# A change to a kernel

A Trainium2 kernel in raw Bass. Each change is traced through the code before it is run; then its result is given, and at the end why.

## The inputs

From the reference program:

~~~python
D_MODEL = 1024
BATCH = 1
SEQ = 256
DEPTH = 1
D_MIX = D_MODEL
ATTN_HEAD_DIM = 64
ATTN_HEADS = (D_MIX // 2) // ATTN_HEAD_DIM
ATTN_WIDTH = ATTN_HEADS * ATTN_HEAD_DIM
DILATED_PATTERNS = ((128, 1), (512, 4), (2048, 16))
ALIBI_MAX_BIAS = 8.0
HGRN_KEY_DIM = 128
HGRN_VAL_DIM = 128
HGRN_HEADS = (D_MIX - ATTN_WIDTH) // HGRN_VAL_DIM
HGRN_WIDTH = HGRN_HEADS * HGRN_VAL_DIM
HGRN_FDIM = HGRN_HEADS * HGRN_KEY_DIM
HGRN_CHUNK = 64
IN_SPLITS = (ATTN_WIDTH, ATTN_WIDTH, ATTN_WIDTH, HGRN_FDIM, HGRN_FDIM, HGRN_FDIM, HGRN_WIDTH, HGRN_WIDTH)
D_IN = 3 * ATTN_WIDTH + 3 * HGRN_FDIM + 2 * HGRN_WIDTH
N_EXPERTS = 16
CAPACITY_FACTOR = 2
D_FF_EXPERT = D_MODEL
NORM_EPS = 1e-6
NEG_INF = -1e30
HEAD_DIM = 64
D_RWKV = D_MODEL // 2
RWKV_HEADS = D_RWKV // HEAD_DIM
DECAY_LORA = 64
ICL_LORA = 64
GATE_LORA = 128
RWKV_GN_EPS = 64e-5
D_MOBA = D_MODEL // 2
MOBA_HEADS = D_MOBA // HEAD_DIM
MOBA_BLOCK = 256
MOBA_TOPK = 3
MOBA_Q_CHUNK = 32
D_SSM = D_MODEL // 2
def setup_inputs(seed=0):
    out = dict(first_inputs(seed))
    for name, value in second_inputs(seed + 1).items():
        if name != "x":
            out[name + "_2"] = value
    return out
def setup_inputs(seed=0):
    import zlib
    import numpy as np
    out = dict(_drawn_inputs(seed))
    spreads = {}
    factors = {'attn_q_norm_w': 5.498,
     'attn_k_norm_w': 5.786,
     'hgrn_lb_fwd': 4.572,
     'hgrn_lb_bwd': 6.532,
     'hgrn_out_norm_w': 3.288,
     'norm2_w': 2.838,
     'rwkv_w2_2': 5.016,
     'rwkv_a0_2': 8.0,
     'rwkv_k_k_2': 37.032,
     'rwkv_k_a_2': 5.346,
     'rwkv_ln_w_2': 34.56,
     'rwkv_ln_b_2': 64.0,
     'ssm_a_re_2': 200.0,
     'ssm_glu_b_2': 58.331,
     'gate_b_2': 4.498,
     'router_group_b_2': 19.154,
     'router_expert_b_2': 17.732,
     'ln2_b_2': 2.735,
     'ssm_a_im_2': 53.736,
     'ssm_b_re_2': 57.872,
     'ssm_b_im_2': 64.0,
     'ssm_c_re_2': 64.0,
     'ssm_c_im_2': 64.0,
     'ssm_log_dt_2': 46.176}
    for name, (base, spread) in spreads.items():
        noise = np.random.default_rng([zlib.crc32(name.encode()), seed]).standard_normal(out[name].shape)
        drawn = base * np.exp(spread * noise) if base else spread * noise
        out[name] = jnp.asarray(drawn.astype(out[name].dtype))
    for name, factor in factors.items():
        out[name] = (out[name] * factor).astype(out[name].dtype)
    return out
~~~

## The kernel

This version passes the check below. Parts that the changes do not touch are left out, as marked.

~~~python
from contextlib import ExitStack
import numpy as np
import concourse.bass as bass
from concourse import mybir
F32 = mybir.dt.float32
ALU = mybir.AluOpType
ACT = mybir.ActivationFunctionType
AXX = mybir.AxisListType.X
P = 128
SEQ = 256
NT = SEQ // P
DM = 1024
KD = DM // P
# ... lines 14 to 26 left out
DEEPNORM_ALPHA = 2 ** 0.25
# ... lines 28 to 31 left out
def shape_constants():
    parts, at = [], {}
    def put(name, a):
        a = np.asarray(a, np.float32).reshape(P, -1)
        at[name] = (sum(x.shape[1] for x in parts), a.shape[1])
        parts.append(a)
    i = np.arange(P)
    put("ident", np.eye(P))
# ... lines 40 to 69 left out
    return np.ascontiguousarray(np.concatenate(parts, 1)), at
COLUMN_VECTORS = [("norm1_w", 8), ("norm2_w", 8), ("norm2_w_by_four", 8), ("q_w", 1), ("k_w", 1), ("lb", 16), ("mu_lora", 2),
                  ("a_re", ST), ("a_im", ST), ("log_dt", ST), ("ssm_d", 4), ("glu_b", 8), ("gate_b", 24)]
LATE_VECTORS = [("ln1_w", 8), ("ln1_b", 8), ("ln1_w_by_eight", 8), ("ln1_b_by_eight", 8)]
ROW_VECTORS = [("out_norm_w", 128), ("router_b", 36), ("mu", 1536), ("w0", HW), ("a0", HW), ("k_k", HW),
               ("k_a", HW), ("r_k", HW), ("gn_w", HW), ("gn_b", HW), ("ln1_w", DM), ("ln1_b", DM),
               ("ln2_w", DM), ("ln2_b", DM)]
SHARED = {
    "l1_rows1": ("l1_sd", 2),
# ... lines 79 to 106 left out
    "r2_picks": ("rw_lora", 1), "r2_done": ("rw_pre", 2), "m2_equal": ("rw_decay", 1),
# ... lines 108 to 114 left out
class Stage:
    def __init__(self, tensor=None, vector=None, scalar=None, gpsimd=None, sync=None, done=None, held=(),
                 mag=None, v=None, y=None, parts=None):
        self.parts = parts
        self.tensor, self.vector, self.scalar, self.gpsimd, self.sync = tensor, vector, scalar, gpsimd, sync
        self.done, self.held, self.mag, self.v, self.y = done, held, mag, v, y
def in_parts(tensor, vector, scalar, **other):
# ... lines 122 to 126 left out
    return Stage(tensor=whole(tensor), vector=whole(vector), scalar=whole(scalar),
                 parts=(tensor, vector, scalar), **other)
# ... lines 129 to 164 left out
def along(ap, extra, where):
    dims = [list(x) for x in ap.ap]
    dims.insert(where, [0, extra])
    return bass.AP(tensor=ap.tensor, offset=ap.offset, ap=dims)
def two_blocks(nc, D, const_at, stop=99):
# ... lines 170 to 172 left out
    def inc(name):
        while name in shared:
            name = shared[name][0]
        if name not in sems:
            sems[name] = ctx.enter_context(nc.semaphore(name))
        return sems[name]
    def count(name, n):
        base, first = 0, name
        while name in shared:
            base += shared[name][1]
            name = shared[name][0]
        return inc(first), n + base
    with ctx:
# ... lines 186 to 214 left out
        def row_source(first, last):
            a, b = row_at[first][0], sum(row_at[last])
            return bass.AP(tensor=D["rows"].tensor, offset=a, ap=[[0, P], [1, b - a]])
# ... lines 218 to 226 left out
        ident = const("ident")
        places2 = ctx.enter_context(nc.sbuf_tensor("places2", [1, TRIPLES + 2], mybir.dt.int32))
        x_sb = cols.take("x", NT * DM).rearrange("p (t d) -> p t d", t=NT)
        def bank(b, n=512):
            return psum[:, b, 0:n]
# ... lines 232 to 289 left out
        def load_inputs(sp):
            sp.dma_start(x_sb, D["x"].rearrange("(t p) d -> p t d", p=P)).then_inc(inc("x_loaded"), 16)
# ... lines 292 to 300 left out
        def norm_turned(tag, src, out, weight, scratch, ones, diagonal, spread):
# ... lines 302 to 313 left out
            def tensor(pe):
                pe.wait_ge(*count("first_loaded", 32))
                pe.wait_ge(*count("x_loaded", 16))
                for j in range(KD // 2):
                    for k in (2 * j, 2 * j + 1):
                        for t in range(NT):
                            mm = pe.transpose(bank(j)[:, (k % 2) * SEQ + t * P:(k % 2) * SEQ + (t + 1) * P],
                                              src[:, t, k * P:(k + 1) * P], ident)
# ... lines 322 to 324 left out
            def vector(dve):
                step = vchain(dve)
# ... lines 327 to 333 left out
                for t in range(NT):
                    dve.tensor_scalar(diagonal[:, t * P:(t + 1) * P], ident, rs[:, t:t + 1], None, ALU.mult)\
# ... lines 336 to 344 left out
            return Stage(tensor=tensor, vector=vector, scalar=scalar)
        the_chain = {}
        def vchain(dve):
            if "v" not in the_chain:
                the_chain["v"] = Chain(dve, "vector_step")
            return the_chain["v"]
# ... lines 351 to 409 left out
        norm1 = norm_turned("n1", x_sb, hT, vec["norm1_w"], scratch, cols.take("n1_ones", P), cols.take("n1_diagonal", SEQ),
# ... lines 411 to 416 left out
        def attention_by_pairs(tag, src, inputs_done, out, mask, norm, qkT=None, banks_free=(), out_banks=(7, 7), second_free=()):
# ... lines 418 to 436 left out
            def prepare(dve):
                step = vchain(dve)
# ... lines 439 to 444 left out
                for t in range(NT):
                    v = qk[:, t].rearrange("p (h d) -> p h d", d=HD)
                    last = dve.tensor_tensor(v, v, along(sd[:, 16 * t:16 * t + 16], HD, 2), ALU.mult)
# ... lines 448 to 461 left out
            def tensor(pe):
# ... lines 463 to 467 left out
                for j in range(4):
                    for c in (2 * j, 2 * j + 1):
                        for t in range(NT):
                            mm = pe.transpose(bank(4 + j)[:, (c % 2) * SEQ + t * P:(c % 2) * SEQ + (t + 1) * P],
                                              src[:, t, c * P:(c + 1) * P], ident)
# ... lines 473 to 485 left out
                def turn(h):
# ... lines 487 to 491 left out
                    for t in range(NT):
                        for k in range(NT):
                            mm = pe.transpose(bank(turned_banks[h % 2])[:, k * SEQ + t * P:k * SEQ + (t + 1) * P],
                                              sc[h % 4][:, t, k * P:(k + 1) * P], ident)
                    mm.then_inc(inc(tag + "_probs_turned"), 1)
                def weigh(p):
                    pe.wait_ge(*count(tag + "_probsT", 2 * p + 2))
                    if norm and p:
                        pe.wait_ge(*count(tag + "_out", p))
                    for k in range(NT):
                        for e in range(2):
                            h = 2 * p + e
                            mm = pe.matmul(weighed(p)[64 * e:64 * e + 64], src[:, k, 2 * HW + h * HD:2 * HW + (h + 1) * HD],
                                           pT[h % 4][:, k], start=(k == 0), stop=(k == NT - 1))
                    mm.then_inc(inc(tag + "_weighed"), 1)
# ... lines 507 to 512 left out
                for p in range(PAIRS):
# ... lines 514 to 519 left out
                    weigh(p)
# ... lines 521 to 524 left out
            def softmax(dve):
                step = vchain(dve)
# ... lines 527 to 537 left out
                def divide(h):
                    dve.wait_ge(*count(tag + "_exp", h + 1))
                    step(dve.reciprocal(rden[:, 2 * h:2 * h + 2], den[:, 2 * h:2 * h + 2]))
                    dve.tensor_tensor(sc[h % 4], sc[h % 4], along(rden[:, 2 * h:2 * h + 2], SEQ, 2), ALU.mult)\
# ... lines 542 to 629 left out
        def hgrn():
# ... lines 631 to 716 left out
            def bounds(dve):
                step = vchain(dve)
# ... lines 719 to 729 left out
            def gates(dve):
                step = vchain(dve)
# ... lines 732 to 753 left out
            def levels(dve):
                step = vchain(dve)
                dve.wait_ge(*count("const_loaded", 32))
                for l in range(7):
                    n = 1 << l
                    for half, number in halves(l):
# ... lines 760 to 766 left out
                        for arr, lower, upper in ((q2, t_b[:, :, 1], t_f[:, :, 0]), (k2, t_f[:, :, 1], t_b[:, :, 0])):
                            for u, other in ((0, lower), (1, upper)):
                                v = arr[:, u, 512 * half:512 * half + 512].rearrange("p (j u i) -> p j u i", u=2, i=n)[:, :, u]
                                last = dve.tensor_tensor(v, v, along(other, n, 2), ALU.mult)
# ... lines 771 to 774 left out
                step(dve.tensor_tensor(lowv, banks(0, 3)[:, 0:LOW * 256].rearrange("p (l e t) -> p l e t", l=LOW, e=8),
                                       along(siblings, 8, 2), ALU.mult))
# ... lines 777 to 780 left out
            def spots(dve):
                step = vchain(dve)
# ... lines 783 to 786 left out
                for r, s, c in at:
                    last = dve.tensor_tensor(score[r, :, s, c:c + 32], score[r, :, s, c:c + 32], along(eye[r], GH, 1), ALU.mult)
# ... lines 789 to 792 left out
            def rows(dve):
                step = vchain(dve)
                dve.wait_ge(*count("hg_o_copied", 1))
                o_heads = o_sb.rearrange("p t (h v) -> p (t h) v", v=P)
                sq = score.rearrange("p h s t -> p (h s t)")[:, 0:1024]
                step(dve.tensor_tensor(sq.rearrange("p (t c) -> p t c", t=NT), o_sb, o_sb, ALU.mult))
                yield
                step(dve.tensor_reduce(ms, sq.rearrange("p (h v) -> p h v", v=P), AXX, ALU.add))
                dve.tensor_scalar(ms, ms, 1.0 / P, RMS_EPS, ALU.mult, ALU.add).then_inc(inc("hg_ms"), 1)
                yield
                dve.wait_ge(*count("hg_sd", 1))
                step(dve.reciprocal(sd, sd))
                step(dve.tensor_tensor(o_heads, o_heads, along(sd, P, 2), ALU.mult))
                yield
                step(dve.tensor_tensor(o_heads, o_heads, along(row["out_norm_w"], 8, 1), ALU.mult))
                yield
                for sem, n in proj2.done:
                    dve.wait_ge(*count(sem, n))
                step(dve.tensor_tensor(o_sb, o_sb, g_in, ALU.mult))
                yield
                dve.wait_ge(*count("hg_gate", 1))
                dve.tensor_tensor(o_sb, o_sb, sig.rearrange("p (t c) -> p t c", t=NT), ALU.mult).then_inc(inc("hg_rows"), 1)
                yield
                for j in range(2):
                    dve.wait_ge(*count("hg_turned", j + 1))
                    dve.tensor_copy(mixT[:, 4 + 2 * j:6 + 2 * j], bank(2 + j).rearrange("p (e s) -> p e s", e=2))\
                       .then_inc(inc("hg_out"), 1)
                    yield
# ... lines 821 to 848 left out
            def products(pe):
# ... lines 850 to 861 left out
                for j in range(2):
                    for c in (2 * j, 2 * j + 1):
                        for t in range(NT):
                            mm = pe.transpose(bank(2 + j)[:, (c % 2) * SEQ + t * P:(c % 2) * SEQ + (t + 1) * P],
                                              o_sb[:, t, c * P:(c + 1) * P], ident)
                    mm.then_inc(inc("hg_turned"), 1)
                    yield
            return Stage(tensor=project_gates, parts=((level_products, products), (bounds, gates, levels, spots, rows),
# ... lines 870 to 888 left out
        def out_and_route():
# ... lines 890 to 926 left out
            def tensor(pe):
                def turn(t, half):
# ... lines 929 to 931 left out
                    for j in range(4):
                        mm = pe.transpose(turned[2 * t + half][:, j * P:(j + 1) * P],
                                          x_sb[:, t, (4 * half + j) * P:(4 * half + j + 1) * P], ident)
# ... lines 935 to 957 left out
                for t in range(NT):
                    mm = pe.transpose(bank(1)[0:E1, t * P:(t + 1) * P], aff[:, t], ident)
                mm.then_inc(inc("r_aff_turned"), 1)
                pe.wait_ge(*count("r_slots", 1))
                for t in range(NT):
                    mm = pe.transpose(bank(6)[:, t * E1:(t + 1) * E1], place[0:E1, t * P:(t + 1) * P], ident[0:E1, 0:E1])
# ... lines 964 to 985 left out
            def turn_gated(pe, n):
# ... lines 987 to 990 left out
                for g in range(2):
                    for t in range(NT):
                        c = (2 * (n % 2) + g) * P
                        mm = pe.transpose(bank((5, 6, 7, 5)[n])[:, g * SEQ + t * P:g * SEQ + (t + 1) * P], src[:, t, c:c + P], ident)
# ... lines 995 to 999 left out
            def scalar(act):
                def square(n, t, c):
                    act.activation(h2[:, t, c], x_sb[:, t, c], ACT.Square, scale=DM ** -0.5, accum_out=squares[:, n:n + 1])\
                       .then_inc(inc("n2_squares"), 1)
                    act.wait_ge(*count("n2_squares", n + 1))
                def rows(t):
                    act.activation(h2[:, t].rearrange("p (h j q) -> p h q j", h=2, j=4),
                                   x_sb[:, t].rearrange("p (h q j) -> p h q j", h=2, j=4), ACT.Copy,
                                   scale=rs[:, t:t + 1]).then_inc(inc("n2_rows"), 1)
# ... lines 1009 to 1019 left out
                rows(0)
                rows(1)
            def weights_first(dve):
                dve.wait_ge(*count("router_loaded", 16))
                dve.tensor_tensor(wr, wr, along(vec["norm2_w"], E1, 2), ALU.mult).then_inc(inc("r_weighted"), 1)
            def vector(dve):
                step = vchain(dve)
                def add_out(t, c):
                    dve.wait_ge(*count("o1_product", 2 * t + c + 1))
                    part = x_sb[:, t, 512 * c:512 * (c + 1)]
# ... lines 1030 to 1057 left out
                dve.tensor_tensor(aff, aff, along(total, E1, 2), ALU.mult).then_inc(inc("r_aff"), 1)
# ... lines 1059 to 1070 left out
                numbers = along(const("slots"), NT, 1)
                for e0, e1 in ((0, FIRST), (FIRST, E1)):
                    c4 = by_tile[:, :, e0 * CAP:e1 * CAP].rearrange("p t (e c) -> p t e c", c=CAP)
                    dve.tensor_tensor(c4, along(slots3[:, :, e0:e1], CAP, 3), along(numbers, e1 - e0, 2), ALU.is_equal)\
                       .then_inc(inc("r_chosen"), 1)
                for half in range(2):
                    dve.wait_ge(*count("r_gathered", half + 1))
                    dve.tensor_tensor(xin[:, 0:FIRST, 4 * half:4 * half + 4].rearrange("p e k c -> p k e c"),
                                      bank(2 + half).rearrange("p (k e c) -> p k e c", k=4, c=CAP),
                                      along(along(vec["norm2_w_by_four"][:, 4 * half:4 * half + 4], FIRST, 2), CAP, 3), ALU.mult)\
                       .then_inc(inc("r_xin"), 1)
            def gate(dve):
                dve.wait_ge(*count("r_gathered", 2 + KD))
                dve.tensor_tensor(gated.rearrange("p (a c) -> p a c", c=CAP), chosen.rearrange("p (a c) -> p a c", c=CAP),
                                  along(aff.rearrange("p t e -> p (t e)"), CAP, 2), ALU.mult).then_inc(inc("r_gated"), 1)
            def gpsimd(pool):
# ... lines 1087 to 1090 left out
                for h in range(2):
                    for e in range(2):
                        c = slice(CAP * e, CAP * e + CAP)
                        last = pool.tensor_tensor(o[:, :, 1 - h, c], i[:, :, h, c], along(w[:, :, h, e], CAP, 2), ALU.mult)
                last.then_inc(inc("r_gated_crossed"), 1)
            return Stage(tensor=tensor, vector=vector, scalar=scalar, gpsimd=gpsimd,
                         parts=(gather_other, take_other, turn_gated, copy_gated, gate, project_first, weights_first))
        routing = out_and_route()
        def experts1():
# ... lines 1100 to 1103 left out
            gather_other, take_other, turn_gated, copy_gated, gate_all = routing.parts[0:5]
# ... lines 1105 to 1126 left out
            def tensor(pe):
# ... lines 1128 to 1138 left out
                for e in range(E1):
# ... lines 1140 to 1164 left out
                    for c in range(4):
                        for r in (slice(0, 64), slice(64, 128)):
                            mm = pe.matmul(turned_ps[r, 64 * c:64 * c + 64], by_four[r, c], ident[r, r], start=True, stop=True)
# ... lines 1168 to 1205 left out
            def vector(dve):
                for e in range(E1):
# ... lines 1208 to 1216 left out
                    if e % 4 == 3:
                        dve.wait_ge(*count("e1_down", e + 1))
                        dve.tensor_copy(y_sb[:, 512:1024], y_ps[:, 512:1024]).then_inc(inc("e1_y1"), 1)
                        for j in range(4):
                            dve.wait_ge(*count("e1_combined", e - 3 + j + 1))
                            part = x_sb[:, j % 2, 512 * (j // 2):512 * (j // 2) + 512]
                            dve.tensor_tensor(part, part, bank(5 + j % 2), ALU.add).then_inc(inc("e1_added"), 1)
            return Stage(tensor=tensor, vector=vector, scalar=scalar, sync=sync,
# ... lines 1225 to 1227 left out
        def ssm_setup():
# ... lines 1229 to 1242 left out
            def vector(dve):
                step = vchain(dve)
# ... lines 1245 to 1286 left out
            return Stage(vector=vector, scalar=scalar, mag=v["mag"], v=v)
        ssm_par = ssm_setup()
        def ssm_tables():
# ... lines 1290 to 1295 left out
            def gpsimd(pool):
# ... lines 1297 to 1305 left out
                cre, cim = (along(v[n], 32, 2) for n in ("cre", "cim"))
# ... lines 1307 to 1318 left out
                for m in range(8):
                    n = 1 << m
                    for a in range(0, n, 64):
                        w = min(n, 64)
                        ec, es = along(v["en_c"], w, 2), along(v["en_s"], w, 2)
# ... lines 1324 to 1338 left out
            return Stage(gpsimd=gpsimd, scalar=scalar)
# ... lines 1340 to 1357 left out
        def turn_x1():
            def tensor(pe):
                for j in range(KD // 2):
                    pe.wait_ge(*count("e1_added", E1 - 2 + 2 * (j // 2)))
                    for k in (2 * j, 2 * j + 1):
                        for t in range(NT):
                            mm = pe.transpose(bank(j)[:, (k % 2) * SEQ + t * P:(k % 2) * SEQ + (t + 1) * P],
                                              x_sb[:, t, k * P:(k + 1) * P], ident)
# ... lines 1366 to 1378 left out
            return Stage(tensor=tensor, vector=vector, scalar=scalar, done=copied)
# ... lines 1380 to 1389 left out
        def ssm():
# ... lines 1391 to 1399 left out
            def tensor(pe):
# ... lines 1401 to 1403 left out
                for r, src in enumerate((bb_re, bb_im)):
                    for q in range(4):
                        mm = pe.transpose(bank(r)[:, q * P:(q + 1) * P], src[:, q * P:(q + 1) * P], ident)
# ... lines 1407 to 1409 left out
                def drive(s):
                    if s >= 2:
                        pe.wait_ge(*count("ssm_rotated", s - 1))
                    for r in range(2):
                        for i in range(2):
                            tile = 2 * s + i
                            rows = slice(32 * (tile % 4), 32 * (tile % 4) + 32)
                            mm = pe.matmul(bank(2 * (s % 2) + i)[:, r * SEQ:(r + 1) * SEQ], bT[rows, r, tile // 4],
                                           uT[rows, tile // 4], start=True, stop=True)
# ... lines 1419 to 1439 left out
            def vector(dve):
                step = vchain(dve)
# ... lines 1442 to 1499 left out
            return Stage(vector=vector, scalar=scalar, gpsimd=gpsimd, y=yT, parts=(tensor, None, None))
# ... lines 1501 to 1505 left out
        def glu_gate():
# ... lines 1507 to 1520 left out
            return Stage(vector=vector, scalar=scalar)
# ... lines 1522 to 1537 left out
        def rwkv():
# ... lines 1539 to 1628 left out
            def tensor(pe):
# ... lines 1630 to 1655 left out
                for j in range(8):
# ... lines 1657 to 1659 left out
                    for q in (2 * half, 2 * half + 1):
                        for t in range(NT):
                            mm = pe.transpose(bank(2 + j % 4)[:, (q % 2) * SEQ + t * P:(q % 2) * SEQ + (t + 1) * P],
                                              src[:, t, q * P:(q + 1) * P], ident)
# ... lines 1664 to 1765 left out
                for j in range(2):
                    for q in (2 * j, 2 * j + 1):
                        for t in range(NT):
                            mm = pe.transpose(bank(j)[:, (q % 2) * SEQ + t * P:(q % 2) * SEQ + (t + 1) * P],
                                              y_sb[:, t, q * P:(q + 1) * P], ident)
# ... lines 1771 to 1773 left out
            def vector(dve):
                step = vchain(dve)
                TT, mul, add, sub = dve.tensor_tensor, ALU.mult, ALU.add, ALU.subtract
                two = lambda a: along(a, NT, 1)
# ... lines 1778 to 1814 left out
                step(TT(kh, kh, along(sd, HD, 2), mul))
# ... lines 1816 to 1833 left out
                for j in range(10):
                    dve.wait_ge(*count("rw_products", j + 1))
                    b = bank(j % 6)
                    if j < 8:
                        out, t, par = (mB, mK)[j // 4], j // 2 % 2, j % 2
                        ins = TT(out[:, t, 4 * par:4 * par + 4], b.rearrange("p (g s) -> p g s", g=4), along(both, 4, 1), mul)
                    else:
                        par = j - 8
                        for t in range(NT):
                            ins = TT(L[:, t, 4 * par:4 * par + 4], b[:, 256 * t:256 * t + 256].rearrange("p (g s) -> p g s", g=4),
                                     along(after, 4, 1), mul)
# ... lines 1845 to 1849 left out
                m16 = lambda a: along(along(a, 8, 1), 2, 1)
                m8 = lambda a: along(a, 8, 1)
# ... lines 1852 to 1875 left out
                for c in range(NCH):
# ... lines 1877 to 1887 left out
                    TT(state, state, along(pc.rearrange("p (q c) -> p q c", q=4)[:, :, c], CH, 2), mul).then_inc(inc("rw_state"), 1)
# ... lines 1889 to 1897 left out
                step(TT(yh, yh, along(ms, HD, 2), add))
# ... lines 1899 to 1901 left out
                for t in range(NT):
                    last = TT(heads(ysq)[:, t], heads(v_)[:, t], along(bonus[:, 8 * t:8 * t + 8], HD, 2), mul)
                dve.wait_ge(*count("rw_gn_sd", 1))
                step(dve.reciprocal(sd, sd))
                step(TT(yh, yh, along(sd, HD, 2), mul))
# ... lines 1907 to 1914 left out
            return Stage(vector=vector, parts=(tensor, None, scalar), y=arT)
# ... lines 1916 to 1923 left out
        def merge():
# ... lines 1925 to 1968 left out
            return Stage(parts=(tensor, vector, None))
# ... lines 1970 to 1985 left out
        x3n = cols.take("x3n", NT * DM).rearrange("p (t d) -> p t d", t=NT)
# ... lines 1987 to 1990 left out
        ln_rows = {n: cols.take(n, DM) for n in ("ln1_w", "ln1_b", "ln2_w", "ln2_b")}
        w2 = [arena[:, a:a + 6144] for a in W2_AT]
        def load_ln_rows(act):
            act.wait_ge(*count("mg_T", KD // 2))
            for n, tile in ln_rows.items():
                act.dma_start(tile, row_source(n, n)).then_inc(inc("ln_rows_loaded"), 16)
            act.dma_start(numbers, D["consts"][:, n_const:]).then_inc(inc("ln_rows_loaded"), 16)
        def out_and_norm():
# ... lines 1999 to 2001 left out
            parts = [tiny(12) for t in range(NT)]
# ... lines 2003 to 2006 left out
            def tensor(pe):
# ... lines 2008 to 2018 left out
                def turn(t, half):
# ... lines 2020 to 2022 left out
                    for j in range(4):
                        mm = pe.transpose(turned[2 * t + half][:, j * P:(j + 1) * P],
                                          x_sb[:, t, (4 * half + j) * P:(4 * half + j + 1) * P], ident)
# ... lines 2026 to 2055 left out
            def scalar(act):
                act.activation(unread, ident[:, 0:1], ACT.Sqrt)
# ... lines 2058 to 2064 left out
            def vector(dve):
                step = vchain(dve)
                dve.memset(ones, 1.0)
                dve.wait_ge(*count("late_loaded", 32))
                dve.tensor_tensor(w_wide[:, :, 1], w_router2, along(late["ln1_b"], 36, 2), ALU.mult)
                dve.tensor_tensor(w_wide[:, :, 0], w_router2, along(late["ln1_w"], 36, 2), ALU.mult).then_inc(inc("o2_wide"), 1)
                def add_out(t, c):
                    dve.wait_ge(*count("o2_product", 2 * t + c + 1))
                    part = x_sb[:, t, 512 * c:512 * (c + 1)]
                    dve.scalar_tensor_tensor(part, part, DEEPNORM_ALPHA, bank(2 * t + c), ALU.mult, ALU.add)\
                       .then_inc(inc("o2_out0"), 1)
                    dve.wait_ge(*count("o2_out0", 2 * t + c + 1))
                    step(dve.bn_stats(parts[t][:, 6 * c:6 * c + 6], part))
                def variance(t):
                    step(dve.bn_aggr(mean_var[t], parts[t]))
# ... lines 2080 to 2088 left out
                def rows():
                    o, i = by_feature(0)
                    dve.tensor_scalar(o, i, shift[:, 0:1], rs[:, 0:1], ALU.add, ALU.mult).then_inc(inc("l1_rows"), 1)
# ... lines 2092 to 2098 left out
                rows()
# ... lines 2100 to 2105 left out
            def by_feature(t):
                return x3n[:, t].rearrange("p (k q) -> p k q", k=KD), x_sb[:, t].rearrange("p (q k) -> p k q", k=KD)
            def normal_rows(act):
# ... lines 2109 to 2111 left out
                act.activation(o, i, ACT.Identity, scale=rs[:, 1:2], bias=ms[:, 1:2]).then_inc(inc("l1_rows1"), 1)
            return Stage(tensor=tensor, vector=vector, scalar=scalar, v=normal_rows)
# ... lines 2114 to 2118 left out
        residual = late_b.take("residual", P)
        tokens2 = [x3T[:, 4 * j:4 * j + 4].rearrange("p k s -> p (k s)").rearrange("p (k c) -> p k c", k=KD) for j in range(2)]
        chosen2 = [late_b.take(f"m2_chosen{j}", NT * P) for j in range(2)]
        def choose(dve, out, u):
            return dve.tensor_tensor(out.rearrange("p (t g c) -> p t g c", t=NT, g=4), along(rank4[:, :, u], HALF_ROOM, 3),
                                     along(triple_numbers.rearrange("p (g c) -> p g c", g=4), NT, 1), ALU.is_equal)
        def gather2(pe, k, out, chosen):
            for t in range(NT):
                mm = pe.matmul(out, x3n[:, t, k * P:(k + 1) * P], chosen[:, t * P:(t + 1) * P], start=(t == 0), stop=(t == NT - 1))
# ... lines 2128 to 2131 left out
        def route2():
# ... lines 2133 to 2146 left out
            def tensor(pe):
                pe.wait_ge(*count("r2_chosen", 1))
                for t in range(NT):
                    mm = pe.transpose(bank(5)[0:E2, t * P:(t + 1) * P], er[:, t], ident)
                mm.then_inc(inc("r2_er_turned"), 1)
                pe.wait_ge(*count("r2_ranks", 1))
                pe.matmul(bank(4)[0:1, 0:E2], rank[0:E2, SEQ - 1:SEQ], ident[0:E2, 0:E2], start=True, stop=True)\
                  .then_inc(inc("r2_counts"), 1)
                pe.wait_ge(*count("r2_local", 1))
                for t in range(NT):
                    mm = pe.transpose(bank(7)[:, t * E2:(t + 1) * E2], er_T[0:E2, t * P:(t + 1) * P], ident[0:E2, 0:E2])
                mm.then_inc(inc("r2_turned_back"), 1)
                pe.wait_ge(*count("l1_rows", 1))
                pe.wait_ge(*count("l1_rows1", 1))
# ... lines 2161 to 2180 left out
            def vector(dve):
                step = vchain(dve)
# ... lines 2183 to 2195 left out
                for t in range(NT):
                    last = dve.tensor_tensor(em[:, t].rearrange("p (g e) -> p g e", g=NG),
                                             lg[:, t, NG:36].rearrange("p (g e) -> p g e", g=NG),
                                             along(rest[:, t, 0:NG], EPG, 2), ALU.add)
# ... lines 2200 to 2219 left out
                of_three = by_three(ranks[:, :, 0:3 * TRIPLES])
                dve.tensor_copy(rank4[:, :, :, 1:4], of_three)
                step(dve.tensor_reduce(rank4[:, :, :, 0], of_three, AXX, ALU.max))
                dve.wait_ge(*count("ln_rows_loaded", 80))
                choose(dve, chosen2[0], 0).then_inc(inc("r2_picks"), 1)
                dve.wait_ge(*count("r2_counts", 1))
                step(dve.tensor_copy(counts, bank(4)[0:1, 0:E2]))
                step(dve.tensor_scalar(over, counts[:, 0:3 * TRIPLES], float(HALF_ROOM), None, ALU.is_gt))
                step(dve.tensor_reduce(how_many, over.rearrange("p (u g) -> p u g", g=3), AXX, ALU.add))
                dve.tensor_reduce(most[:, 0:1], how_many, AXX, ALU.max)
                step(dve.tensor_reduce(most[:, 1:2], counts, AXX, ALU.max))
                step(dve.tensor_tensor(over, over, late_const("w2_from_first")[0:1], ALU.mult))
                step(dve.tensor_reduce(how_many, over.rearrange("p (u g) -> p u g", g=3), AXX, ALU.add))
                dve.tensor_tensor(places2[:, 0:TRIPLES], how_many, late_const("w2_first")[0:1], ALU.add)
# ... lines 2234 to 2248 stand in the diff
                dve.wait_ge(*count("r2_group", 1))
                step(dve.tensor_tensor(esum, esum, gsum, ALU.mult))
                step(dve.reciprocal(esum, esum))
                step(dve.tensor_tensor(weight2, weight2, along(esum, E2, 2), ALU.mult))
                w = weight2[:, :, 0:3 * TRIPLES]
# ... lines 2254 to 2260 stand in the diff
                self.parts = [tiny(12) for t in range(NT)]
                self.mean_var = [tiny(2) for t in range(NT)]
                self.ms, self.sd, self.rs, self.unread = tiny(NT), tiny(NT), tiny(NT), tiny(1)
            def statistics(self, dve, t):
                step = vchain(dve)
                for n in range(2):
                    last = dve.bn_stats(self.parts[t][:, 6 * n:6 * n + 6], bank(2 * t + n))
                step(last)
                step(dve.bn_aggr(self.mean_var[t], self.parts[t]))
                dve.tensor_scalar(self.ms[:, t:t + 1], self.mean_var[t][:, 1:2], LN_EPS, None, ALU.add).then_inc(inc("l2_var"), 1)
            def scalar(self, act):
                act.activation(self.unread, ident[:, 0:1], ACT.Sqrt)
                for t in range(NT):
                    act.wait_ge(*count("l2_var", t + 1))
                    act.activation(self.sd[:, t:t + 1], self.ms[:, t:t + 1], ACT.Sqrt).then_inc(inc("l2_sd"), 1)
            def rows(self, dve):
                step = vchain(dve)
                dve.wait_ge(*count("ln_rows_loaded", 80))
                for t in range(NT):
                    dve.wait_ge(*count("l2_sd", t + 1))
                    step(dve.reciprocal(self.rs[:, t:t + 1], self.sd[:, t:t + 1]))
                    for n in range(2):
                        c = slice(512 * n, 512 * n + 512)
                        dve.scalar_tensor_tensor(x_sb[:, t, c], bank(2 * t + n), self.mean_var[t][:, 0:1], ln_rows["ln2_w"][:, c],
                                                 ALU.subtract, ALU.mult).then_inc(inc("l2_scaled"), 1)
                        dve.wait_ge(*count("l2_scaled", 2 * t + n + 1))
                        dve.scalar_tensor_tensor(x_sb[:, t, c], x_sb[:, t, c], self.rs[:, t:t + 1], ln_rows["ln2_b"][:, c],
                                                 ALU.mult, ALU.add).then_inc(inc("l2_out"), 1)
        finish = Finish()
        def experts2():
# ... lines 2291 to 2298 left out
            a0 = cols.log["ln1_w"][0]
            turned = [arena[:, a0 + 512 * j:a0 + 512 * (j + 1)] for j in range(2)]
            a0 = cols.log["ln1_b"][0]
# ... lines 2302 to 2357 left out
            def tensor(pe):
                def turn(hid, picked):
                    by_two = hid.rearrange("p (q f) -> p f q", f=2)
                    for f in range(2):
                        pe.transpose(turned_ps[:, f * P:(f + 1) * P], by_two[:, f], ident)
                    for t in range(NT):
                        mm = pe.transpose(turned_ps[:, (2 + t) * P:(3 + t) * P], picked[:, t * P:(t + 1) * P], ident)
# ... lines 2365 to 2372 left out
                def products_in(tokens, groups):
                    wide = P // len(groups)
                    for k in range(KD):
                        for g, w in enumerate(groups):
                            mm = pe.matmul(in_ps[wide * g:wide * (g + 1)].rearrange("p (j n) -> p j n", j=2),
                                           tokens[:, k, wide * g:wide * (g + 1)], gates_up(w)[:, k],
                                           start=(k == 0), stop=(k == KD - 1))
                    mm.then_inc(inc("m2_in"), 1)
                def products_down(turned, groups):
                    wide = P // len(groups)
                    for n in range(2):
                        for f in range(2):
                            for g, w in enumerate(groups):
                                mm = pe.matmul(y_ps[wide * g:wide * (g + 1), 512 * n:512 * (n + 1)],
# ... lines 2387 to 2392 stand in the diff
                            return [w2[e % W2_SLOTS] for e in experts_of(u)]
                        at = pe.value_load(places2[:, u:u + 1], min_val=0, max_val=max(W2_AT))
                        return [arena[:, bass.ds(at, 6144)], *(w2[e % W2_SLOTS] for e in experts_of(u))]
                    for u in range(LAST + 1):
                        groups = weights_of(u)
                        if u:
                            pe.wait_ge(*count("m2_tokens", u))
                        for e in experts_of(u):
                            pe.wait_ge(*count(f"m2_in_loaded{e % W2_SLOTS}", 32 * (e // W2_SLOTS + 1)))
                        products_in(tokens2[u % 2], groups)
                        if u < LAST:
                            pe.wait_ge(*count("m2_picks", u + 1))
                            if u:
                                pe.wait_ge(*count("m2_y0", u))
                                pe.wait_ge(*count("m2_y1", u))
                            for k in range(KD):
# ... lines 2409 to 2414 stand in the diff
                        turn(hid[u % 2], picked[u % 2])
                        if u < LAST:
                            pe.wait_ge(*count("m2_tokens", u + 1))
                        pe.wait_ge(*count("m2_turned_out", u + 1))
                        for e in experts_of(u):
                            pe.wait_ge(*count(f"m2_down_loaded{e % W2_SLOTS}", 16 * (e // W2_SLOTS + 1)))
                        products_down(turned[u % 2], groups)
                        if u >= LAST - 1:
                            pe.wait_ge(*count("m2_y0", u + 1))
                            pe.wait_ge(*count("m2_y1", u + 1))
                            combine(turned[u % 2], u == LAST)
                def many(pe):
                    def unit(pe, g, u, last):
                        pair, sub, q = of_unit(g, u)
                        done = g * R + (u + 1)
                        pe.wait_ge(*count("m2_picks", done))
                        for k in range(KD):
                            mm = gather2(pe, k, y_ps[:, k * P:(k + 1) * P], chosen2[0])
                            if k % 4 == 3:
                                mm.then_inc(inc("m2_gathered"), 1)
                        groups = [w2[2 * q], w2[2 * q + 1]]
                        for h in range(2):
                            pe.wait_ge(*count(f"m2_in_loaded{2 * q + h}", g * 32 + 32))
                            pe.wait_ge(*count(f"m2_down_loaded{2 * q + h}", g * 16 + 16))
                        pe.wait_ge(*count("m2_tokens", done))
                        products_in(tokens2[0], groups)
                        pe.wait_ge(*count("m2_hid", done))
                        turn(hid[0], picked[0])
                        pe.wait_ge(*count("m2_turned_out", done))
                        products_down(turned[0], groups)
# ... lines 2445 to 2455 stand in the diff
                    for k in range(KD):
                        if k % 4 == 0:
                            act.wait_ge(*count("m2_gathered", gathered + k // 4 + 1))
                        ins = take_tokens(act, tokens, k, y_ps[:, k * P:(k + 1) * P])
                    ins.then_inc(inc("m2_tokens"), 1)
                def few(act):
                    for u in range(LAST + 1):
                        act.wait_ge(*count("m2_in", u + 1))
                        act.activation(hid[u % 2], in_ps[:, 0:FF2], ACT.Sigmoid).then_inc(inc("m2_sigmoid"), 1)
                        if u < LAST:
                            tokens_from(tokens2[(u + 1) % 2], 2 * u)
                        act.wait_ge(*count("m2_turned", u + 1))
                        act.activation(turned[u % 2], turned_ps, ACT.Copy).then_inc(inc("m2_turned_out"), 1)
                        act.wait_ge(*count("m2_down", u + 1))
                        act.activation(y_sb[:, 512:1024], y_ps[:, 512:1024], ACT.Copy).then_inc(inc("m2_y1"), 1)
# ... lines 2471 to 2483 left out
            def vector(dve):
                step = vchain(dve)
# ... lines 2486 to 2488 left out
                    dve.wait_ge(*count("m2_silu", done))
                    dve.tensor_tensor(hid, hid, in_ps[:, FF2:2 * FF2], ALU.mult).then_inc(inc("m2_hid"), 1)
                def take_out(done):
                    dve.wait_ge(*count("m2_down", done))
                    dve.tensor_copy(y_sb[:, 0:512], y_ps[:, 0:512]).then_inc(inc("m2_y0"), 1)
                def choose_pair(out, pair, sub):
                    o = out.rearrange("p (t h c) -> p t h c", t=NT, h=2)
                    numbers = iota[:, ROOM * sub:ROOM * (sub + 1)]
                    return dve.tensor_tensor(o, along(rank2[:, :, bass.ds(pair * 2, 2)], ROOM, 3),
                                             along(along(numbers, 2, 1), NT, 1), ALU.is_equal)
                def weigh_pair(out, src, pair):
                    o, i = (a.rearrange("p (t h c) -> p t h c", t=NT, h=2) for a in (out, src))
                    dve.tensor_tensor(o, i, along(weight2[:, :, bass.ds(pair * 2, 2)], ROOM, 3), ALU.mult)
                def few(dve):
# ... lines 2503 to 2512 stand in the diff
                            choose_pair(chosen2[LAST % 2], PAIRS - 1, 0).then_inc(inc("m2_picks"), 1)
                            dve.wait_ge(*count("m2_picks", LAST))
                            weigh_pair(picked[LAST % 2], chosen2[LAST % 2], PAIRS - 1)
                        multiply(hid[u % 2], u + 1)
                        take_out(u + 1)
                def many(dve):
                    def unit(dve, g, u, last):
                        pair, sub, q = of_unit(g, u)
                        done = g * R + (u + 1)
                        choose_pair(chosen2[0], pair, sub).then_inc(inc("m2_picks"), 1)
                        dve.wait_ge(*count("m2_picks", done))
                        weigh_pair(picked[0], chosen2[0], pair)
# ... lines 2525 to 2530 stand in the diff
                for t in range(NT):
                    dve.wait_ge(*count("m2_combined", t + 1))
                    finish.statistics(dve, t)
                finish.rows(dve)
            return Stage(tensor=tensor, vector=vector, scalar=scalar, sync=sync)
        moe2 = experts2()
        def store(sp):
            for t in range(NT):
                for n in range(2):
                    c = slice(512 * n, 512 * n + 512)
                    sp.wait_ge(*count("l2_out", 2 * t + n + 1))
                    sp.dma_start(D["out"][t * P:(t + 1) * P, c], x_sb[:, t, c]).then_inc(inc("out_stored"), 16)
            sp.wait_ge(*count("out_stored", 64))
        block = ctx.enter_context(nc.Block())
        @block.sync
        def _(sp):
# ... lines 2547 to 2552 left out
        def _(pe):
            norm1.tensor(pe)
            hgrn2.tensor(pe)
            level_products, hgrn_products = hgrn2.parts[0]
            take_turns(pe, "pppp" + "llp" * 8, p=proj1.parts[0], l=level_products)
            take_turns(pe, "aaaa" + "hh" + "ta" + "ta" + "ta" + "ta" + "tt" + "txt" + "hh" + "txtx" + "txtx" + "ttxt" + "xt",
                       a=proj2.parts[0], t=attention1.parts[0], h=hgrn_products, x=routing.parts[5])
# ... lines 2560 to 2563 left out
            beside_rwkv = one_after_other(proj_qkv2.parts[0], proj_gates_tail.parts[0])(pe)
            take_turns(pe, "abab" + "aabaabaa" + "bbaabaa" + "bbaabcc" + "bb" + "cccc" + "b" + "ccc", a=proj_rkv.parts[0],
                       b=ssm_scan.parts[0], c=lambda pe: (next(beside_rwkv) for _ in range(9)))
            glu_proj.tensor(pe)
            take_turns(pe, "gr" + "ggr" + "g" * 7 + "r" + "ggr" + "gr" * 6 + "r" + "gr" + "grrgr" * 3 + "gggggg" + "t" + "mm" + "t" + "r" + "mmtm" + "ttmtmm" + "ttmttmm" + "ttmtmm" + "ttmt",
                       g=lambda pe: beside_rwkv, r=rwkv7.parts[0], t=attention2.parts[0], m=merged.parts[0])
            out_norm2.tensor(pe)
            routing2.tensor(pe)
            moe2.tensor(pe)
        @block.vector
        def _(dve):
            norm1.vector(dve)
            ssm_par.vector(dve)
            bounds, gates, levels, spots, hgrn_rows = hgrn2.parts[1]
            bounds(dve)
            gates(dve)
            heads1 = attention1.parts[1](dve)
            take_turns(dve, "lllllll" + "l" + "t" + "l" + "t", l=levels, t=lambda dve: (next(heads1) for _ in range(2)))
            spots(dve)
            routing.parts[6](dve)
# ... lines 2584 to 2594 left out
            take_turns(dve, "mttmtmtt" + "mt" * 4, m=merged.parts[1], t=attention2.parts[1])
            routing2.vector(dve)
            moe2.vector(dve)
        @block.scalar
        def _(act):
            norm1.scalar(act)
            ssm_par.scalar(act)
            bounds_exp, sigmoids, pairs, hgrn_outputs = hgrn2.parts[2]
            bounds_exp(act)
            sigmoids(act)
            exps1 = attention1.parts[2](act)
            take_turns(act, "k" + "cc" + "k" + "c" + "kk" + "c" + "k" + "c" + "k" + "t" + "c", k=pairs, c=proj1.parts[1],
                       t=lambda act: (next(exps1) for _ in range(1)))
            take_turns(act, "cchh" + "tc" + "ttt" + "ctt" + "h", c=proj2.parts[1],
# ... lines 2609 to 2615 left out
            copies_beside = proj_qkv2.parts[1](act)
# ... lines 2617 to 2619 left out
            rwkv_steps = rwkv7.parts[2](act)
            next(rwkv_steps)
            next(copies_beside)
            copies_tail = proj_gates_tail.parts[1](act)
            glu_proj.scalar(act)
            glu.scalar(act)
            take_turns(act, "grr" + "gr" + "rr" + "gggg" + "rg" + "rrg" * 2 + "rgr" * 4 + "g" + "r" + "gg" + "tr",
                       g=lambda act: one_more(copies_beside, copies_tail), r=lambda act: rwkv_steps, t=attention2.parts[2])
            load_ln_rows(act)
            out_norm2.scalar(act)
            routing2.scalar(act)
# ... lines 2631 to 2638 left out
def kernel(**inputs):
# ... lines 2640 to 2658 left out
    for n in ("ln1_w", "ln1_b"):
        vectors[n] = column(a(n + "_2")[0], 8)
        vectors[n + "_by_eight"] = np.reshape(a(n + "_2")[0], (P, 8))
    rows = {
# ... lines 2663 to 2665 left out
        "ln1_w": a("ln1_w_2"), "ln1_b": a("ln1_b_2"), "ln2_w": a("ln2_w_2"), "ln2_b": a("ln2_b_2"),
# ... lines 2667 to 2674 left out
    arrays = {
        "x": a("x")[0], "consts": consts,
        "vectors": np.concatenate([vectors[n] for n, _ in COLUMN_VECTORS + LATE_VECTORS], 1),
        "rows": np.concatenate([np.reshape(rows[n], (1, -1)) for n, _ in ROW_VECTORS], 1),
# ... lines 2679 to 2694 left out
~~~

## The check

Each version is built for the chip and then run in the instruction-level simulator with its race detector on. The run must end, and the outputs must be finite and agree with the reference within bounds. A version can fail by a data race, a semaphore race, a deadlock, NaN or inf, wrong values, a read of memory that it has not written, or a refusal by the build. The simulator fills memory that was never written with NaN and refuses most reads of bytes that still belong to an earlier tile.

## Change 1, to the kernel above

~~~diff
--- before.py
+++ after.py
@@ -2234,15 +2234,6 @@
                 dve.scalar_tensor_tensor(places2[:, TRIPLES:TRIPLES + 1], most[:, 0:1], float(ROOM), most[:, 1:2],
                                          ALU.mult, ALU.max).then_inc(inc("r2_begin"), 1)
                 step(dve.tensor_copy(rank2, ranks))
-                dve.wait_ge(*count("l1_rows", 1))
-                dve.wait_ge(*count("l1_rows1", 1))
-                for t in range(NT):
-                    by_eight = lambda a: a.rearrange("p (q k) -> p k q", k=KD)
-                    last = dve.tensor_tensor(by_eight(x_sb[:, t]), x3n[:, t].rearrange("p (k q) -> p k q", k=KD),
-                                             by_eight(ln_rows["ln1_w"]), ALU.mult)
-                step(last)
-                step(dve.tensor_tensor(x_sb, x_sb, along(ln_rows["ln1_b"], NT, 1), ALU.add))
-                step(dve.tensor_scalar(residual, ident, DEEPNORM_ALPHA, None, ALU.mult))
                 dve.wait_ge(*count("r2_exp", 1))
                 step(dve.tensor_tensor(weight2, weight2, er, ALU.mult))
                 step(dve.tensor_reduce(esum, weight2, AXX, ALU.add))
@@ -2254,7 +2245,18 @@
                 dve.tensor_copy(weight4[:, :, :, 1:4], by_three(w))
                 step(dve.scalar_tensor_tensor(late_weight, rank2[:, :, 0:3 * TRIPLES], float(HALF_ROOM), w, ALU.is_gt, ALU.mult))
                 dve.tensor_reduce(weight4[:, :, :, 0], by_three(late_weight), AXX, ALU.add).then_inc(inc("r2_done"), 1)
-            return Stage(tensor=tensor, vector=vector, scalar=scalar)
+            def rows(dve):
+                step = vchain(dve)
+                dve.wait_ge(*count("l1_rows", 1))
+                dve.wait_ge(*count("l1_rows1", 1))
+                for t in range(NT):
+                    by_eight = lambda a: a.rearrange("p (q k) -> p k q", k=KD)
+                    last = dve.tensor_tensor(by_eight(x_sb[:, t]), x3n[:, t].rearrange("p (k q) -> p k q", k=KD),
+                                             by_eight(ln_rows["ln1_w"]), ALU.mult)
+                step(last)
+                dve.tensor_tensor(x_sb, x_sb, along(ln_rows["ln1_b"], NT, 1), ALU.add)
+                dve.tensor_scalar(residual, ident, DEEPNORM_ALPHA, None, ALU.mult).then_inc(inc("r2_rows"), 1)
+            return Stage(tensor=tensor, vector=vector, scalar=scalar, parts=(None, rows, None))
         routing2 = route2()
         class Finish:
             def __init__(self):
@@ -2387,6 +2389,10 @@
                                                turned[:, f * P + wide * g:f * P + wide * (g + 1)],
                                                downs(w)[:, f, 512 * n:512 * (n + 1)], start=(f == 0), stop=(f == 1))
                     mm.then_inc(inc("m2_down"), 1)
+                def begin_sums(pe):
+                    pe.wait_ge(*count("r2_rows", 1))
+                    for j in range(4):
+                        pe.matmul(bank(j), residual, x_sb[:, j // 2, 512 * (j % 2):512 * (j % 2 + 1)], start=True, stop=False)
                 def few(pe):
                     def weights_of(u):
                         if u == LAST:
@@ -2409,6 +2415,8 @@
                                 mm = gather2(pe, k, y_ps[:, k * P:(k + 1) * P], chosen2[(u + 1) % 2])
                                 if k % 4 == 3:
                                     mm.then_inc(inc("m2_gathered"), 1)
+                        if u == 0:
+                            begin_sums(pe)
                         if 0 < u < LAST:
                             combine(turned[(u - 1) % 2], False)
                         pe.wait_ge(*count("m2_hid", u + 1))
@@ -2445,11 +2453,9 @@
                         pe.wait_ge(*count("m2_y0", done))
                         pe.wait_ge(*count("m2_y1", done))
                         combine(turned[0], last)
+                    begin_sums(pe)
                     pair_units(pe, unit)
                 pe.wait_ge(*count("r2_tokens", 1))
-                pe.wait_ge(*count("r2_done", 1))
-                for j in range(4):
-                    pe.matmul(bank(j), residual, x_sb[:, j // 2, 512 * (j % 2):512 * (j % 2 + 1)], start=True, stop=False)
                 either(pe, few, many)
             def scalar(act):
                 def tokens_from(tokens, gathered):
@@ -2503,10 +2509,12 @@
                     def weigh(u):
                         o, i = (a.rearrange("p (t g c) -> p t g c", t=NT, g=4) for a in (picked[u % 2], chosen2[u % 2]))
                         dve.tensor_tensor(o, i, along(weight4[:, :, u], HALF_ROOM, 3), ALU.mult)
-                    weigh(0)
                     for u in range(LAST + 1):
                         if u + 1 < LAST:
                             choose(dve, chosen2[(u + 1) % 2], u + 1).then_inc(inc("m2_picks"), 1)
+                            if u == 0:
+                                weigh(0)
+                                routing2.parts[1](dve)
                             dve.wait_ge(*count("m2_picks", u + 1))
                             weigh(u + 1)
                         if u + 1 == LAST:
@@ -2525,6 +2533,7 @@
                         multiply(hid[0], done)
                         take_out(done)
                     dve.wait_ge(*count("r2_gathered", KD // 2))
+                    routing2.parts[1](dve)
                     pair_units(dve, unit)
                 dve.wait_ge(*count("r2_done", 1))
                 either(dve, few, many)
~~~

### Trace

1. Hunks, in order.
 - Routing vector: the `l1_rows`/`l1_rows1` waits, the three `x_sb` ops and the `residual` write leave, with four `step` calls on `vector_step`.
 - `route2` return: the same work becomes `rows(dve)`, published as `parts[1]`, with one `step(last)` and a new increment `r2_rows`.
 - `begin_sums(pe)`: new, waits `r2_rows` 1, then four starting matmuls into banks 0 to 3.
 - PE `few`: `begin_sums` at u = 0, after the gathers.
 - PE `many`: `begin_sums` before `pair_units`; the `r2_done` wait and the four matmuls before `either` go.
 - DVE `few`: `weigh(0)` moves behind the first `choose`, followed by `routing2.parts[1](dve)`.
 - DVE `many`: `routing2.parts[1](dve)` before `pair_units`.

2. Does the routing vector still work without the block? After `step(dve.tensor_copy(rank2, ranks))` comes `dve.wait_ge(*count("r2_exp", 1))`, then the `weight2` product. Neither reads `x_sb` or `residual`. The next printed reader of both is `begin_sums`, behind `r2_rows`. The two removed `l1_rows` waits reappear in `rows` ahead of the reads of `x3n`, so those reads keep their producers.

3. Inside `rows`: two products, one per t, write `x_sb`; `step(last)` sits on t = 1. The `ln1_b` add reads `x_sb` after that. The add carries no increment of its own; the `residual` write carries `r2_rows`. The Trainium skill's PSUM page gives VectorE a strict FIFO queue, and an increment on an engine instruction fires on its completion. The add is issued before the `residual` write, and the two share no bytes. PE reading both after `r2_rows` 1 therefore has an order for each.

4. Banks 0 to 3: do earlier DVE reads still precede the starting matmuls? `add_out` of the previous stage reads `bank(2 * t + c)` on DVE, earlier in DVE's program than `r2_rows`. In `few`, `combine` first runs at u = 1, and `begin_sums` stands at u = 0, so `start=True` precedes every accumulation. In `many` it precedes all units. The group order holds.

5. Cross waits in `few`, u = 0. PE: `products_in`, wait `m2_picks` 1, eight gathers, wait `r2_rows` 1. DVE: `choose(chosen2[1], 1)` raises `m2_picks` to 1, `weigh(0)`, `rows`, wait `m2_picks` 1, `weigh(1)`, then `multiply`. `rows` needs only `l1_rows` and `l1_rows1`, finished in an earlier stage. No PE-DVE cycle arises there. At a middle trip, u = 1, PE goes through `m2_y0`/`m2_y1` as before; at the last trip nothing changed.

6. The dropped PE wait on `r2_done`. `products_in` at u = 0 now starts after `r2_tokens` and whatever `either` waits for. ScalarE then writes `hid[0]` on `m2_in` 1. Meanwhile `rows` reads `ln_rows["ln1_w"]` and `ln_rows["ln1_b"]`. `turned` is laid over `ln1_w`: `a0 = cols.log["ln1_w"][0]`, two pieces of 512 columns, exactly its 1024. `turned[0]` is written after `m2_turned` 1, which follows `m2_hid` 1, which DVE raises after `rows`. That overlap is ordered. What lies over `ln1_b` is in omitted lines: `y_sb` would be safe (written after `m2_down`), while `hid` or `picked` would not. The same holds for whether `in_ps` shares a bank with `ranks`. These stay open and carry no verdict.

7. The new semaphore `r2_rows` is taken by `inc` unless a left-out `SHARED` line names it. The total of names cannot be formed, so whether it fits the hardware semaphores cannot be settled here.

8. The `step` now inside a branch. `either(dve, few, many)` chooses between two bodies at run time: PE reads `places2` with `value_load`, and `places2` holds values computed on the chip. Both bodies are emitted at build. In the old version the printed `few` and `many` bodies on DVE contain no `step`: only explicit `then_inc` and `wait_ge`. The new version calls `rows` in both, and `rows` runs `step = vchain(dve)` and `step(last)`.

9. What does that do to the count? `vchain` keeps one object: `if "v" not in the_chain: the_chain["v"] = Chain(dve, "vector_step")`. All DVE stages share that one chain, so its target must grow from stage to stage as the code is emitted. The body of `Chain` is omitted; the use implies increment, then wait for the running total, as dependent ops follow each `step` directly. Let N be the total before `either`. Emitting `few` makes its step N + 1. Emitting `many` afterwards makes its step N + 2.

10. Run `few`: the semaphore goes N to N + 1, its wait for N + 1 passes, and the branch completes. DVE then waits `m2_combined` 1 and enters `finish.statistics`. There `step(last)` on `bn_stats` is emitted as total N + 3. At run time the increment brings the semaphore to N + 2, since `many` never ran. DVE waits for N + 3; its only visible incrementer is DVE itself, now blocked.

11. Run `many`: its step raises the semaphore to N + 1 and waits for N + 2 inside `rows`. DVE stops before `pair_units`; PE stops in `begin_sums` on `r2_rows`. If `either` emits `many` first, the roles swap and each path still lacks one increment.

12. Could something rebalance the chain? `either` is omitted, but no printed DVE branch held a step before, so the old code gave it no cause to save and restore the count. The count of `r2_rows` itself is unaffected: its target is the literal 1, with one increment in either body.

13. Consequence on the `few` path: `l2_var` is never raised, ScalarE waits in `finish.scalar`, `l2_out` never comes, and `store` waits in turn. The run cannot end.

14. Weighing: the unpaired chain increment blocks both runtime paths on every schedule, given an ordinary counting `Chain`. The overlay of `ln1_b`, the bank of `in_ps` and the semaphore total are only possible faults behind omitted lines. The forecast is a hang: in `finish.statistics` after `few`, or in `rows` itself under `many`.

Verdict before the run: it deadlocks (chance of passing: 12 in 100).

### Result

The version deadlocked.

~~~text
DeadlockException: Deadlock detected!
simulate(): machine quiescent with 13 timeline(s) still parked — deadlock:
  Core 0: DVE waits for an instruction of its own.
  The program has branches, so an instruction said to be still to come may never run.
  Core 0: DVE is stuck at I-9126 (BNStatsAggregate, kernel.py:2271): vector_step (Sem226) is 199 and must be >= 200. DVE I-9126 (BNStatsAggregate, kernel.py:2271) would add 1, but DVE is stuck at it; 4 more instructions would add to it.
  Core 0: SP is stuck at I-503 (DMACopy, kernel.py:2551): o1_out0 (Sem128) is 10 and must be >= 11. DVE I-9142 (TensorScalarPtr, kernel.py:2289) would add 1, but comes 9 i
~~~

## Trying a fix

Step 10 found this. `vector_step` is 199, short of the 200 that `bn_aggr` needs from `step(last)` on `bn_stats`; with N = 197, the untaken branch's `rows` step is the missing one. `rows` needs a branch-local count; `r2_rows` serves, reaching 2 on either path.

~~~diff
--- before.py
+++ after.py
@@ -2247,5 +2247,4 @@
                 dve.tensor_reduce(weight4[:, :, :, 0], by_three(late_weight), AXX, ALU.add).then_inc(inc("r2_done"), 1)
             def rows(dve):
-                step = vchain(dve)
                 dve.wait_ge(*count("l1_rows", 1))
                 dve.wait_ge(*count("l1_rows1", 1))
@@ -2254,5 +2253,6 @@
                     last = dve.tensor_tensor(by_eight(x_sb[:, t]), x3n[:, t].rearrange("p (k q) -> p k q", k=KD),
                                              by_eight(ln_rows["ln1_w"]), ALU.mult)
-                step(last)
+                last.then_inc(inc("r2_rows"), 1)
+                dve.wait_ge(*count("r2_rows", 1))
                 dve.tensor_tensor(x_sb, x_sb, along(ln_rows["ln1_b"], NT, 1), ALU.add)
                 dve.tensor_scalar(residual, ident, DEEPNORM_ALPHA, None, ALU.mult).then_inc(inc("r2_rows"), 1)
@@ -2391,5 +2391,5 @@
                     mm.then_inc(inc("m2_down"), 1)
                 def begin_sums(pe):
-                    pe.wait_ge(*count("r2_rows", 1))
+                    pe.wait_ge(*count("r2_rows", 2))
                     for j in range(4):
                         pe.matmul(bank(j), residual, x_sb[:, j // 2, 512 * (j % 2):512 * (j % 2 + 1)], start=True, stop=False)
~~~

Neither branch now advances the build-time total of `vector_step`, so `finish.statistics` asks for a count that is reached. The second `r2_rows` increment follows DVE's wait for 1, and PE waits for 2, so no count is ambiguous and no semaphore is added. What may lie over `ln1_b` stays the main risk. DVE passed the whole taken branch without a reported race, which favours a pass. Chance of passing: 88 in 100.

The patched version passed the check.

The run confirms that the branch's vector-chain step was the fault; the patched version was not run on a chip. The patch cures it: the wait between the products and the `ln1_b` add stays, one for one, on a count that either path reaches. Nothing of the change is given up. Calling `rows` once before `either` would also keep the chain's count right, but it gives up the place behind the first `choose` in `few`. No run is shown to have taken `many`.

## Why change 1 failed

The rule comes from the code: a wait whose target is counted while the program is built can be met only if at least as many increments execute as the target counts. Before change 1 the block stood in the routing vector, ahead of `either`, so both paths executed its steps. A chip would hang as well: a semaphore wait above any value that can arrive is unsatisfiable, which the Trainium skill's page on debugging hangs lists as a cause of hangs.

The trace in hindsight. The forecast was right, by the right cause; steps 8 to 10 decided it. Step 10's place is borne out: after the branch, in `finish.statistics`, one increment short.

Step 11 holds by the same count: the body emitted first passes its own `rows` and stops only in `finish.statistics`, while the other would stop inside `rows`. The failing run got past `rows`, so it took the body emitted first; the message does not name that body, and no run shows the other.

Step 1 is false in one number: the block that leaves holds three `step` calls, on `last`, on the `ln1_b` add and on the `residual` write, not four. The forecast does not rest on it.

`Chain` and `either` were left out; the message settles how the count behaves. The doubts in steps 6 and 7 were not faults met here: the patched version also drops PE's `r2_done` wait, keeps `r2_rows` and leaves `rows` inside the branches.

To carry over. When code that advances a build-time semaphore count moves into alternative runtime branches, compare the emitted total with the increments that each path executes, and look at the waits inside each branch and at the first wait after the branches join.
